# A change to a kernel

A Trainium2 kernel in Tile. Each change is traced through the code before it is run; then its result is given, and at the end why.

## The inputs

From the reference program:

~~~python
D_MODEL = 2048
BATCH = 1
SEQ = 512
DEPTH = 1
GRID_W = 64
CTX_LEN = 256
EPS = 1e-6
N_MOD = 6
RW_HEAD_DIM = 64
RW_WIDTH = D_MODEL // 2
RW_HEADS = RW_WIDTH // RW_HEAD_DIM
DECAY_LORA = 64
AAA_LORA = 64
GATE_LORA = 160
LNX_EPS = 64e-5
RW_STATE_COLS = 2 * RW_WIDTH + 2 * DECAY_LORA + 2 * AAA_LORA
RW_COLS = RW_STATE_COLS + RW_WIDTH + GATE_LORA
RET_WIDTH = D_MODEL - RW_WIDTH
RET_HEADS = 8
RET_HEAD_DIM = RET_WIDTH // RET_HEADS
RET_CHUNK = 128
ROPE_BASE = 10000.0
RET_STATE_COLS = 2 * RET_WIDTH
RET_COLS = 4 * RET_WIDTH
P_IN = RW_COLS + RET_COLS
D_MIX = RW_WIDTH + RET_WIDTH
D_FF = 5632
kernel_name = 'hybrid_rwkv7_retention_convglu_dit'
_first_inputs = setup_inputs
~~~

The reference program's inputs, by name, type and shape:

~~~text
x: float32 [1, 512, 2048]
c: float32 [1, 2048]
ctx: float32 [1, 256, 2048]
c_ctx: float32 [2048]
w_ada: float32 [1, 2048, 12288]
b_ada: float32 [1, 12288]
norm_pre_mix: float32 [1, 2048]
norm_post_mix: float32 [1, 2048]
norm_pre_ffn: float32 [1, 2048]
norm_post_ffn: float32 [1, 2048]
w_in: float32 [1, 2048, 7584]
rw_conv: float32 [1, 3, 3488]
rw_w0: float32 [1, 2, 1024]
rw_w_up: float32 [1, 2, 64, 1024]
rw_a0: float32 [1, 2, 1024]
rw_a_up: float32 [1, 2, 64, 1024]
rw_g_up: float32 [1, 160, 1024]
rw_k_k: float32 [1, 1024]
rw_k_a: float32 [1, 1024]
rw_r_k: float32 [1, 16, 64]
rw_lnx_w: float32 [1, 1024]
rw_lnx_b: float32 [1, 1024]
w_out: float32 [1, 2048, 2048]
ffn_w_gate: float32 [1, 2048, 5632]
ffn_w_up: float32 [1, 2048, 5632]
ffn_conv: float32 [1, 3, 3, 5632]
ffn_conv_b: float32 [1, 5632]
ffn_w_down: float32 [1, 5632, 2048]
~~~

## The kernel

This version passes the check below. Parts that the changes do not touch are left out, as marked.

~~~python
import math
from contextlib import ExitStack
import numpy as np
import concourse.bass as bass
from concourse import mybir
F32 = mybir.dt.float32
F32R = mybir.dt.float32r
AF = mybir.ActivationFunctionType
ALU = mybir.AluOpType
PSUM = bass.MemoryType.PSUM
DRAM = bass.MemoryType.DRAM
D = 2048
KT = D // 128
L = 512
LC = 256
NP = 8
NH = 8
NF = 44
NQ = 4
FQ = NF // NQ
CDEC = math.exp(-0.5)
T_WD, T_AD, T_K, T_V, T_R, T_G0, T_RK, T_RV, T_RQ, T_RG = 16, 17, 0, 8, 18, 26, 27, 35, 43, 51
PK_K, PK_A, PR_K, PLNW, PLNB, PW0, PA0, PNPRE, PNPOST, PFPRE, PFPOST, PCONV, PFCB, PFCW, PBADA = range(15)
PLEN = [NP, NP, NP, NP, NP, 2 * NP, 2 * NP, KT, KT, KT, KT, 28 * 3, NF, NF * 9, 96]
POFF = np.concatenate([[0], np.cumsum(PLEN)]).tolist()
NPAR = POFF[-1]
class Obj:
    pass
def flat(ap):
    return ap.rearrange("p s t -> p (s t)")
class Kernel:
    def __init__(self, tc, a, out):
        self.tc, self.nc, self.a, self.out = tc, tc.nc, a, out
        self.es = ExitStack()
    def pool(self, es, name, bufs=1, **kw):
        return es.enter_context(self.tc.tile_pool(name=name, bufs=bufs, **kw))
    def bank(self):
        return self.ps_rw.tile([128, 512], F32, name="bank")
    def gbank(self):
        return self.ps_g.tile([128, 512], F32, name="gbank")
    def cbank(self):
        return self.ps_c.tile([128, 512], F32, name="cbank" if self.ps_c is not self.ps_rw else "bank")
    def t2(self):
        return self.work.tile([128, 520], F32, name="t2", bufs=10)
    def t4(self):
        return self.work.tile([128, 1024], F32, name="t4", bufs=3)
    def t1(self):
        return self.work.tile([128, 256], F32, name="t1", bufs=2)
    def sv(self):
        return self.work.tile([128, 2, 2, 128], F32, name="sv", bufs=3)
    def w(self):
        return self.work.tile([128, 256], F32, name="w", bufs=3)
    def half(self, src, pool, bufs):
        nc = self.nc
        n, m = src.shape[1:]
        raw = self.wp.tile([128, 8, 128], F32, name="raw", bufs=2)
        nc.sync.dma_start(raw[:, 0:n, 0:m], src)
        hi = pool.tile([128, 8, 128], F32R, name="whi", bufs=bufs)
        lo = pool.tile([128, 8, 128], F32R, name="wlo", bufs=bufs)
        nc.scalar.copy(hi[:, 0:n, 0:m], raw[:, 0:n, 0:m])
        nc.vector.tensor_tensor(lo[:, 0:n, 0:m], raw[:, 0:n, 0:m], hi[:, 0:n, 0:m].bitcast(F32), op=ALU.subtract)
        return hi[:, :, 0:m], lo[:, :, 0:m]
    def weights(self, src, nk):
        for k0 in range(0, nk, 8):
            n = min(8, nk - k0)
            hi, lo = self.half(src[:, k0:k0 + n], self.wp, 2)
            for k in range(n):
                yield k0 + k, hi[:, k], lo[:, k]
    def gemm(self, src, nk, xh, xl):
        m = src.shape[2]
        ps = self.gbank()
        n = xh(0).shape[1]
        o = ps[0:m, 0:n]
        for k, hi, lo in self.weights(src, nk):
            self.nc.tensor.matmul(o, hi, xh(k), start=(k == 0), stop=False)
            self.nc.tensor.matmul(o, hi, xl(k), start=False, stop=False)
            self.nc.tensor.matmul(o, lo, xh(k), start=False, stop=(k == nk - 1))
        return o
    def split(self, src, hi, lo, bias=None):
        nc = self.nc
        if bias is None:
            nc.scalar.copy(hi, src)
            nc.vector.tensor_tensor(lo, src, hi.bitcast(F32), op=ALU.subtract)
        else:
            nc.scalar.activation(hi, src, AF.Identity, bias=bias)
            nc.vector.scalar_tensor_tensor(lo, src, bias, hi.bitcast(F32), op0=ALU.add, op1=ALU.subtract)
    def par(self, i, n=None):
        return self.prm[:, POFF[i]:POFF[i + 1]]
    def run(self):
        nc, a = self.nc, self.a
        with ExitStack() as es:
            self.cp = self.pool(es, "const")
            self.wp = self.pool(es, "weights")
            self.dr = self.pool(es, "dram", space=DRAM)
            self.setup()
            with ExitStack() as es1:
                self.keep = self.pool(es1, "keep")
                self.lo = [[self.keep.tile([128, n], F32, name=f"{c}{n}") for c in ("tw", "ta")] for n in (LC, L)]
                with ExitStack() as es2:
                    self.ps_g = self.pool(es2, "ps_g", bufs=3, space=PSUM)
                    self.ps_rw = self.ps_c = self.pool(es2, "ps_rw", bufs=5, space=PSUM)
                    self.xp = self.pool(es2, "x_lat", side="right", reuse_waits="tile")
                    with ExitStack() as es3:
                        self.xc = self.pool(es3, "x_ctx", side="right", reuse_waits="tile")
                        with ExitStack() as es4:
                            self.sp = self.pool(es4, "start", side="right", reuse_waits="tile")
                            self.start()
                        self.rcon = self.pool(es1, "rw_const")
                        self.rw_setup()
                        self.context_proj()
                    with ExitStack() as es3:
                        self.work = self.pool(es3, "work_ctx", reuse_waits="tile")
                        self.bw = self.work
                        self.context()
                        self.latent_proj_ret()
                    with ExitStack() as es3:
                        self.rp = self.pool(es3, "ret", reuse_waits="tile")
                        self.latent_gate()
                        for h in range(NH):
                            self.retention(h)
                            self.latent_proj_rw(h)
                with ExitStack() as es2:
                    self.ps_c = self.pool(es2, "ps_c", bufs=4, space=PSUM)
                    self.ps_rw = self.pool(es2, "ps_p", bufs=4, space=PSUM)
                    self.work = self.pool(es2, "work", reuse_waits="tile")
                    bw = [self.pool(es2, f"batch{i}", reuse_waits="tile") for i in range(2)]
                    self.bw = bw[0]
                    B = self.latent(0)
                    for p in range(NP):
                        self.rw_chain(B)
                        old = B
                        if p + 1 < NP:
                            self.bw = bw[(p + 1) % 2]
                            B = self.latent(p + 1)
                        self.rw_out(old)
                        self.ada_rest(p)
            self.ps_g = self.pool(es, "ps_g2", bufs=5, space=PSUM)
            self.ps_rw = self.pool(es, "ps_rw2", bufs=3, space=PSUM)
            with ExitStack() as es1:
                self.fp = self.pool(es1, "ffn_h", reuse_waits="tile")
                with ExitStack() as es2:
                    self.mp = self.pool(es2, "mix", side="right", reuse_waits="tile")
                    self.mix_out()
                with ExitStack() as es2:
                    self.qp = self.pool(es2, "ffn", reuse_waits="tile")
                    self.ffn()
    def const(self, name, pool=None, dtype=F32):
        src = self.a[name]
        t = (pool or self.cp).tile(list(src.shape), dtype, name="c_" + name)
        self.nc.sync.dma_start(t, src)
        return t
    def setup(self):
        nc = self.nc
# ... lines 154 to 157 left out
        self.ones = self.cp.tile([128, 128], F32, name="ones")
        nc.vector.memset(self.ones, 1.0)
        self.eps = self.cp.tile([128, 1], F32, name="eps")
        nc.vector.memset(self.eps, 1e-6)
        self.sc = self.cp.tile([128, KT, 32], F32, name="sc")
        nc.vector.memset(self.sc, 0.0)
        nc.scalar.activation(self.sc[:, :, 0:2], self.cc, AF.Silu)
        self.s1 = self.cp.tile([128, KT, 2], F32, name="s1")
        self.sh1 = self.cp.tile([128, KT, 2], F32, name="sh1")
        self.mod = self.cp.tile([128, 4, KT], F32, name="mod")
        self.conv_w = self.par(PCONV).rearrange("p (t w) -> p t w", w=3)
        self.states = self.dr.tile([NP, 64, 2, 128], F32, name="states")
        self.kv_c = self.dr.tile([2, NP, 128, LC], F32, name="kv_c")
        self.kvr = self.dr.tile([3, NP, 128, L], F32, name="kvr")
        self.ret_s = self.dr.tile([NH, 128, 2, 128], F32, name="ret_s")
        self.ret_t = self.dr.tile([4, NH, 128, L], F32, name="ret_t")
        self.o_mix = self.dr.tile([KT, 128, L], F32, name="o_mix")
    def rw_setup(self):
# ... lines 176 to 179 left out
        self.smask = self.const("smask", P)
        self.cmask = self.const("cmask", P)
        self.rdec = self.const("rdec", P)
        self.k_k, self.k_a, self.r_k = self.par(PK_K), self.par(PK_A), self.par(PR_K)
        self.lnx_w, self.lnx_b = self.par(PLNW), self.par(PLNB)
        self.kah = P.tile([128, NP], F32, name="kah")
        self.kam = P.tile([128, NP], F32, name="kam")
        self.w0h = P.tile([128, 2, NP], F32, name="w0h")
        self.a0h = P.tile([128, 2, NP], F32, name="a0h")
        nc.vector.tensor_scalar(self.kah, self.k_a, 0.5, None, op0=ALU.mult)
        nc.vector.tensor_scalar(self.kam, self.k_a, -0.5, 1.0, op0=ALU.mult, op1=ALU.add)
        nc.vector.tensor_scalar(self.w0h.rearrange("p d n -> p (d n)"), self.par(PW0), 0.5, None, op0=ALU.mult)
        nc.vector.tensor_scalar(self.a0h.rearrange("p d n -> p (d n)"), self.par(PA0), 0.5, None, op0=ALU.mult)
        self.eps12 = P.tile([128, 1], F32, name="eps12")
        nc.vector.memset(self.eps12, 1e-12)
        self.epslnx = P.tile([128, 1], F32, name="epslnx")
        nc.vector.memset(self.epslnx, 64e-5)
        self.sg0 = P.tile([128, L], F32, name="sg0")
        self.sg1 = P.tile([32, L], F32, name="sg1")
    def ada_block(self, pool, src, tag="ada", bufs=3):
        nc = self.nc
        ps = self.bank()
        for k0 in range(0, KT, 4):
            w = pool.tile([128, 4, 256], F32, name=tag, bufs=bufs)
            nc.sync.dma_start(w, src[:, k0:k0 + 4])
            for k in range(4):
                kt = k0 + k
                q = kt % 4
                nc.tensor.matmul(ps[32 * q:32 * q + 32, 0:256], self.sc[:, kt], w[:, k], start=(kt < 4), stop=(kt >= KT - 4))
        t = pool.tile([128, 256], F32, name=tag + "_t", bufs=2)
        nc.scalar.copy(t, ps[:, 0:256])
        pt = self.bank()
        for i in range(2):
            nc.tensor.matmul(pt[:, 2 * i:2 * i + 2], t[:, 128 * i:128 * i + 128], self.sel, start=True, stop=True)
        return pt
    def rstd(self, pool, ss, n, width, name):
        nc = self.nc
        r = pool.tile([128, n], F32, name=name)
        nc.scalar.activation(r, ss, AF.Sqrt, scale=1.0 / width, bias=self.eps)
        nc.vector.reciprocal(r, r)
        return r
    def start(self):
        nc, a, sp = self.nc, self.a, self.sp
        xs, rs = [], []
        for pool, name, n, tag in ((self.xc, "ctxT", LC, "cl"), (self.xp, "xT", L, "xl")):
            ps = self.gbank()
            raw = []
            for k in range(KT):
                t = pool.tile([128, n], F32, name=f"{tag}r{k}", tag=f"{tag}{k}")
                nc.sync.dma_start(t, a[name][:, k])
                sq = sp.tile([128, L], F32, name="sq", bufs=2)[:, 0:n]
                nc.scalar.activation(sq, t, AF.Square)
                nc.tensor.matmul(ps[:, 0:n], self.ones, sq, start=(k == 0), stop=(k == KT - 1))
                raw.append(t)
            xs.append(raw)
            rs.append(self.rstd(sp, ps[:, 0:n], n, D, f"r{n}"))
        b = self.par(PBADA).rearrange("p (m k) -> p m k", m=6)
        npre = self.par(PNPRE)
        tiles = (T_WD, T_AD, T_K, T_V)
        pl = [self.gbank() for _ in range(3)] + [self.bank()]
        pc = [self.bank() for _ in range(2)]
        self.xh, self.xl, self.xch, self.xcl = [], [], [], []
        def mod(k):
            pt = self.ada_block(sp, a["ada1"][k], bufs=5)
            nc.vector.tensor_scalar(self.sh1[:, k], pt[:, 0:2], b[:, 0, k:k + 1], None, op0=ALU.add)
            t = sp.tile([128, 2], F32, name="sc1", bufs=2)
            nc.vector.tensor_scalar(t, pt[:, 2:4], b[:, 1, k:k + 1], 1.0, op0=ALU.add, op1=ALU.add)
            nc.vector.tensor_scalar(self.s1[:, k], t, npre[:, k:k + 1], None, op0=ALU.mult)
            for i, (pool, n, c, his, los) in enumerate(((self.xc, LC, "c", self.xch, self.xcl), (self.xp, L, "x", self.xh, self.xl))):
                y = sp.tile([128, L], F32, name="y", bufs=2)[:, 0:n]
                nc.vector.scalar_tensor_tensor(y, xs[i][k], self.s1[:, k, 1 - i:2 - i], rs[i], op0=ALU.mult, op1=ALU.mult)
                his.append(pool.tile([128, n], F32R, name=f"{c}h{k}"))
                los.append(pool.tile([128, n], F32R, name=f"{c}l{k}", tag=f"{c}l{k}"))
                self.split(y, his[k], los[k], bias=self.sh1[:, k, 1 - i:2 - i])
        mod(0)
        for k in range(KT):
            if k % 8 == 0:
                ws = []
                for i, tile in enumerate(tiles):
                    j = (k // 8) * len(tiles) + i
                    ws.append(self.half(a["w_in"][tile][:, k:k + 8], *((sp, 4) if j % 6 >= 2 else (self.wp, 2))))
            if k + 1 < KT:
                mod(k + 1)
            for i in range(len(tiles)):
                hi, lo = (w[:, k % 8] for w in ws[i])
                for o, xh, xl, first, last in ((pl[i], self.xh[k], self.xl[k], True, True),
                                               (pc[i // 2][:, LC * (i % 2):LC * (i % 2) + LC], self.xch[k], self.xcl[k], i % 2 == 0, i % 2 == 1)):
                    nc.tensor.matmul(o, hi, xh, start=(first and k == 0), stop=False)
                    nc.tensor.matmul(o, hi, xl, start=False, stop=False)
                    nc.tensor.matmul(o, lo, xh, start=False, stop=(last and k == KT - 1))
        for ctx in (True, False):
            for i in range(2):
                self.lora(ctx, i, pc[0][:, LC * i:LC * i + LC] if ctx else pl[i])
            for i in range(2):
                self.rw_store(ctx, i, 0, pc[1][:, LC * i:LC * i + LC] if ctx else pl[2 + i])
    def proj(self, tile, ctx):
        src = self.a["w_g1"] if tile is None else self.a["w_in"][tile]
        if ctx:
            return self.gemm(src, KT, lambda k: self.xch[k], lambda k: self.xcl[k])
        return self.gemm(src, KT, lambda k: self.xh[k], lambda k: self.xl[k])
    def conv3(self, ps, out, ci):
        nc = self.nc
        m, n = out.shape
        w = self.conv_w[0:m, ci]
        nc.scalar.activation(out, ps, AF.Copy, scale=w[:, 1:2])
        nc.vector.scalar_tensor_tensor(out[:, 1:n], ps[:, 0:n - 1], w[:, 0:1], out[:, 1:n], op0=ALU.mult, op1=ALU.add)
        nc.vector.scalar_tensor_tensor(out[:, 0:n - 1], ps[:, 1:n], w[:, 2:3], out[:, 0:n - 1], op0=ALU.mult, op1=ALU.add)
    def ev(self):
        return self.keep.tile([128, L], F32, name="ev", bufs=2)
    def lora(self, ctx, i, ps):
        nc = self.nc
        n = LC if ctx else L
        dst = self.lo[0 if ctx else 1][i]
        if i == 1:
            self.conv3(ps, dst, T_AD)
        else:
            t = self.ev()[:, 0:n]
            self.conv3(ps, t, T_WD)
            nc.scalar.activation(dst, t, AF.Tanh)
    def rw_store(self, ctx, i, p, ps):
        t = self.ev()[:, 0:(LC if ctx else L)]
        self.conv3(ps, t, (T_K, T_V, T_R)[i] + p)
        self.nc.sync.dma_start(self.kv_c[i, p] if ctx else self.kvr[i, p], t)
    def context_proj(self):
        for p in range(1, NP):
            for i in range(2):
                self.rw_store(True, i, p, self.proj((T_K, T_V)[i] + p, True))
        for h in range(NH):
            self.ret_context(h)
    def rw_load(self, ctx, i, groups):
        t = self.bw.tile([128, 8, 64], F32, name="kvr"[i])
        for s0, n, p in groups:
            self.nc.sync.dma_start(flat(t[:, s0:s0 + n]), self.kv_c[i, p] if ctx else self.kvr[i, p])
        return t
    def context(self):
        for b in range(NP // 2):
            B = Obj()
            B.groups = [(0, 4, 2 * b), (4, 4, 2 * b + 1)]
            B.r, B.first = None, True
            B.k, B.v = (self.rw_load(True, i, B.groups) for i in range(2))
            B.tw = lambda d, s0, n: self.lo[0][0][64 * d:64 * d + 64]
            B.ta = lambda d, s0, n: self.lo[0][1][64 * d:64 * d + 64]
            self.rw_prep(B)
            self.rw_chain(B)
    def latent_proj_ret(self):
        nc = self.nc
        for h in range(NH):
            for i, tile in enumerate((T_RK, T_RV, T_RQ, T_RG)):
                t = self.ev()
                nc.scalar.activation(t, self.proj(tile + h, False), AF.Silu if i == 3 else AF.Copy)
                nc.sync.dma_start(self.ret_t[i, h], t)
    def latent_gate(self):
        nc = self.nc
        for tile, m, ci, dst in ((T_G0, 128, T_G0, self.sg0), (None, 32, 27, self.sg1)):
            t = self.ev()[0:m]
            self.conv3(self.proj(tile, False), t, ci)
            nc.scalar.activation(dst, t, AF.Sigmoid)
    def latent_proj_rw(self, p):
        for i in range(3):
            if p or i == 2:
                self.rw_store(False, i, p, self.proj((T_K, T_V, T_R)[i] + p, False))
    def latent(self, p):
        B = Obj()
        B.groups = [(0, 8, p)]
        B.first = False
        B.k, B.v, B.r = (self.rw_load(False, i, B.groups) for i in range(3))
        B.tw = lambda d, s0, n: self.lo[1][0][64 * d:64 * d + 64]
        B.ta = lambda d, s0, n: self.lo[1][1][64 * d:64 * d + 64]
        self.rw_prep(B)
        return B
    def ret_context(self, h):
        nc = self.nc
# ... lines 352 to 356 left out
        nc.scalar.copy(v, pv)
        pt = self.bank()
        for c in range(2):
            nc.tensor.transpose(pt[:, c * 128:(c + 1) * 128], k[:, c * 128:(c + 1) * 128], self.ident)
            nc.tensor.transpose(pt[:, (2 + c) * 128:(3 + c) * 128], v[:, c * 128:(c + 1) * 128], self.ident)
        vt = self.xc.tile([128, 256], F32, name="rcv", bufs=1)
        nc.scalar.copy(vt, pt[:, 256:512])
        kt = self.xc.tile([128, 512], F32, name="rck", bufs=1)
        for c in range(2):
            for d in range(2):
                nc.vector.tensor_scalar(kt[:, (2 * d + c) * 128:(2 * d + c + 1) * 128], pt[:, c * 128:(c + 1) * 128],
                                        self.rdec[:, h, 2 * d + c:2 * d + c + 1], None, op0=ALU.mult)
        ps = self.bank()
        for d in range(2):
            for c in range(2):
# ... lines 372 to 376 left out
    def retention(self, h):
        nc, a, rp = self.nc, self.a, self.rp
        if h == 0:
            self.rope = rp.tile([128, 4, L], F32, name="rope")
            nc.sync.dma_start(self.rope, a["rope"])
        dec = rp.tile([128, 896], F32, name="dec", bufs=2)
        nc.sync.dma_start(dec, a["rtab"][h])
        gam = rp.tile([128, 2, L], F32, name="gam", bufs=2)
        nc.sync.dma_start(gam, a["rgam"][h:h + 1].broadcast_to([128, 2, L]))
        st = rp.tile([128, 2, 128], F32, name="rst", bufs=2)
        nc.sync.dma_start(st, self.ret_s[h])
        def ld(i, name):
            t = rp.tile([128, L], F32, name=name, bufs=2)
            nc.sync.dma_start(t, self.ret_t[i, h])
            return t
        v, g = ld(1, "rv"), ld(3, "rg")
        rot = []
        for j, i in enumerate((2, 0)):
            x = ld(i, "rx")
            xs = rp.tile([128, L], F32, name="rxs", bufs=2)
# ... lines 397 to 399 left out
            y = rp.tile([128, L], F32, name="rot", bufs=4)
            nc.vector.tensor_tensor(y, x, self.rope[:, 2 * j], op=ALU.mult)
            t = rp.tile([128, L], F32, name="rtmp", bufs=2)
# ... lines 403 to 406 left out
        qd = rp.tile([128, 2, L], F32, name="qd", bufs=2)
        nc.gpsimd.tensor_tensor(qd[:, 0], q, gam[:, 0], op=ALU.mult)
        nc.gpsimd.tensor_tensor(qd[:, 1], q, gam[:, 1], op=ALU.mult)
        pv = self.bank()
        for c in range(4):
            nc.tensor.transpose(pv[:, c * 128:(c + 1) * 128], v[:, c * 128:(c + 1) * 128], self.ident)
        vt = rp.tile([128, 4, 128], F32, name="rvt", bufs=2)
        nc.scalar.copy(flat(vt), pv)
        pr = []
        for c in range(4):
            ps = self.bank()
            nc.tensor.matmul(ps, k[:, c * 128:(c + 1) * 128], q, start=True, stop=True)
            t = rp.tile([128, L], F32, name="prob", bufs=4)
            nc.vector.tensor_tensor(t, ps, dec[:, 384 - 128 * c:896 - 128 * c], op=ALU.mult)
            pr.append(t)
        py = self.gbank()
        for c in range(4):
            nc.tensor.matmul(py, vt[:, c], pr[c], start=(c == 0), stop=False)
        for d in range(2):
            nc.tensor.matmul(py, st[:, d], qd[:, d], start=False, stop=(d == 1))
        sq = rp.tile([128, L], F32, name="rsq", bufs=2)
        nc.scalar.activation(sq, py, AF.Square)
        pn = self.bank()
        nc.tensor.matmul(pn, self.ones, sq, start=True, stop=True)
        sd = rp.tile([128, L], F32, name="rsd", bufs=2)
        nc.scalar.activation(sd, pn, AF.Sqrt, scale=1.0 / 128, bias=self.eps)
        nc.vector.reciprocal(sd, sd)
        o = rp.tile([128, L], F32, name="ro", bufs=2)
        nc.vector.tensor_tensor(o, py, sd, op=ALU.mult)
        nc.vector.tensor_tensor(o, o, g, op=ALU.mult)
        nc.sync.dma_start(self.o_mix[NP + h], o)
    def ada_rest(self, p):
        nc = self.nc
        if p == 0:
            self.ap = self.work
        b = self.par(PBADA).rearrange("p (m k) -> p m k", m=6)
        for i in range(4 * p, 4 * p + 4):
            m, j = divmod(i, KT // 2)
            pt = self.ada_block(self.ap, self.a["ada2"][m, j], bufs=2)
            nc.vector.tensor_tensor(self.mod[:, m, 2 * j:2 * j + 2], pt[:, 0:4:2], b[:, 2 + m, 2 * j:2 * j + 2], op=ALU.add)
        if p < NP - 1:
            return
        nc.vector.tensor_tensor(self.mod[:, 0], self.mod[:, 0], self.par(PNPOST), op=ALU.mult)
        nc.vector.scalar_tensor_tensor(self.mod[:, 2], self.mod[:, 2], 1.0, self.par(PFPRE), op0=ALU.add, op1=ALU.mult)
        nc.vector.tensor_tensor(self.mod[:, 3], self.mod[:, 3], self.par(PFPOST), op=ALU.mult)
    def mix_out(self):
        nc, a, mp = self.nc, self.a, self.mp
        oh, ol = [], []
        for k in range(KT):
            t = mp.tile([128, L], F32, name="om", bufs=2)
            nc.sync.dma_start(t, self.o_mix[k])
            h, l = self.fp.tile([128, L], F32R, name=f"hh{k}"), self.fp.tile([128, L], F32R, name=f"hl{k}")
# ... lines 459 to 461 left out
        acc = mp.tile([128, L], F32, name="acc")
        ys = []
        for c in range(KT):
            ps = self.gemm(a["w_out"][c], KT, lambda k: oh[k], lambda k: ol[k])
            y = mp.tile([128, L], F32, name=f"y{c}")
# ... lines 467 to 469 left out
        ps = self.bank()
        nc.tensor.matmul(ps, self.ones, acc, start=True, stop=True)
        r = self.rstd(mp, ps, L, D, "r1")
        self.x1 = self.dr.tile([KT, 128, L], F32, name="x1")
        acc2 = mp.tile([128, L], F32, name="acc2")
        for c in range(KT):
            x = mp.tile([128, L], F32, name="xin", bufs=3)
# ... lines 477 to 481 left out
        ps = self.bank()
        nc.tensor.matmul(ps, self.ones, acc2, start=True, stop=True)
        r = self.rstd(mp, ps, L, D, "r2")
        self.hh = [self.fp.tile([128, L], F32R, name=f"hh{k}") for k in range(KT)]
        self.hl = [self.fp.tile([128, L], F32R, name=f"hl{k}") for k in range(KT)]
        for c in range(KT):
            t = mp.tile([128, L], F32, name="ht", bufs=3)
            nc.vector.scalar_tensor_tensor(t, ys[c], self.mod[:, 2, c:c + 1], r, op0=ALU.mult, op1=ALU.mult)
            self.split(t, self.hh[c], self.hl[c], bias=self.mod[:, 1, c:c + 1])
    def add_square(self, pool, acc, src, first):
        nc = self.nc
        if first:
            nc.scalar.activation(acc, src, AF.Square)
        else:
            sq = pool.tile([128, L], F32, name="sqs", bufs=2)
            nc.scalar.activation(sq, src, AF.Square)
            nc.vector.tensor_tensor(acc, acc, sq, op=ALU.add)
    def ffn(self):
# ... lines 500 to 503 left out
        for i in range(2):
            gpad = qp.tile([128, 10, 66], F32, name=f"grid{i}")
            nc.gpsimd.memset(gpad, 0.0)
            grids.append(gpad)
        yacc = [qp.tile([128, L], F32, name=f"yf{c}") for c in range(KT)]
        xh, xl = (lambda k: self.hh[k]), (lambda k: self.hl[k])
        ss = qp.tile([128, L], F32, name="ss")
        for q in range(NQ):
            dh = [qp.tile([128, L], F32R, name=f"dh{j}") for j in range(FQ)]
            dl = [qp.tile([128, L], F32R, name=f"dl{j}") for j in range(FQ)]
            for j in range(FQ):
# ... lines 515 to 518 left out
                acc = qp.tile([128, 8, 64], F32, name="cacc", bufs=2)
# ... lines 520 to 523 left out
                s = qp.tile([128, L], F32, name="sil", bufs=2)
                nc.scalar.activation(s, flat(acc), AF.Silu)
                pu = self.gemm(a["w_up_ffn"][f], KT, xh, xl)
                hid = qp.tile([128, L], F32, name="hid", bufs=2)
                nc.vector.tensor_tensor(hid, pu, s, op=ALU.mult)
                self.split(hid, dh[j], dl[j])
            for c in range(KT):
# ... lines 531 to 535 left out
                if q == NQ - 1:
                    self.add_square(qp, ss, yacc[c], c == 0)
        ps = self.bank()
        nc.tensor.matmul(ps, self.ones, ss, start=True, stop=True)
        r = self.rstd(qp, ps, L, D, "r3")
        for c in range(KT):
            x = qp.tile([128, L], F32, name="xres", bufs=3)
# ... lines 543 to 546 left out
    def rw_prep(self, B):
        nc, work = self.nc, self.work
        ctx = B.r is None
        B.up = {}
        for s0, n, p in B.groups:
            B.up[p] = work.tile([128, 4, 128], F32, name="up", bufs=2)
            nc.sync.dma_start(B.up[p], self.a["ups"][p])
        sq = self.t2()
        for s0, n, p in B.groups:
            nc.scalar.activation(sq[:, s0 * 64:(s0 + n) * 64], flat(B.k[:, s0:s0 + n]), AF.Square, scale=self.k_k[:, p:p + 1])
        ps = self.bank()
        nc.tensor.matmul(ps, self.ones_blk, sq[:, 0:512], start=True, stop=True)
        n1 = self.t2()
        nc.scalar.activation(n1[:, 0:512], ps, AF.Sqrt, bias=self.eps12)
        n2 = self.t2()
        nc.vector.reciprocal(n2[:, 0:512], n1[:, 0:512])
        B.kkn = work.tile([128, 8, 64], F32, name="kkn")
# ... lines 564 to 566 left out
        B.rt = self.bw.tile([128, 2, 8, 128], F32, name="rt")
        B.vt = self.bw.tile([128, 8, 128], F32, name="vt")[64:128]
        pv = self.bank()
        for j in range(4):
            nc.tensor.transpose(pv[:, j * 128:(j + 1) * 128], flat(B.v[:, 2 * j:2 * j + 2]), self.ident)
# ... lines 572 to 575 left out
        for d in range(2):
            pz = self.bank()
            for s0, n, p in B.groups:
                nc.tensor.matmul(pz[:, s0 * 64:(s0 + n) * 64], B.up[p][64 * d:64 * d + 64, 0], B.tw(d, s0, n),
                                 start=True, stop=True)
            s = self.t2()
            sv3 = s.rearrange("p (s t) -> p s t", t=65)
            z = 0 if d == 0 else 64
            nc.gpsimd.memset(sv3[:, :, z:z + 1], 0.0)
            sv = sv3[:, :, 1 - d:65 - d]
# ... lines 586 to 589 left out
            B.sw.append(s)
            pz = self.bank()
            for s0, n, p in B.groups:
                nc.tensor.matmul(pz[:, s0 * 64:(s0 + n) * 64], B.up[p][64 * d:64 * d + 64, 1], B.ta(d, s0, n),
                                 start=True, stop=True)
            a = self.t2()
            for s0, n, p in B.groups:
                nc.scalar.activation(a[:, s0 * 64:(s0 + n) * 64], pz[:, s0 * 64:(s0 + n) * 64], AF.Tanh, bias=self.a0h[:, d, p:p + 1], scale=0.5)
            B.sa.append(a)
        B.xa, B.bkt = [], []
        B.nt = work.tile([128, 16, 64], F32, name="nt")
        B.lc = self.bw.tile([64, 8, 2, 2], F32, name="lc")
# ... lines 602 to 605 left out
    def rw_dir(self, B, d):
        nc, work = self.nc, self.work
        ctx = B.r is None
        c = self.t2()
        s = B.sw[d]
        if d == 0:
            nc.vector.tensor_tensor_scan(c, self.smask, s, 0.0, op0=ALU.mult, op1=ALU.add)
        else:
            nc.vector.tensor_tensor_scan(c[:, ::-1], self.smask, s[:, ::-1], 0.0, op0=ALU.mult, op1=ALU.add)
        lam, ilam = self.t2(), self.t2()
        nc.scalar.activation(lam, c, AF.Exp, scale=-CDEC / 2)
        nc.scalar.activation(ilam, c, AF.Exp, scale=CDEC / 2)
        lv, iv = lam.rearrange("p (s t) -> p s t", t=65), ilam.rearrange("p (s t) -> p s t", t=65)
        linc, lprev = lv[:, :, 1 - d:65 - d], lv[:, :, d:64 + d]
        iinc = iv[:, :, 1 - d:65 - d]
        lend = lv[:, :, 64] if d == 0 else lv[:, :, 0]
        for s0, n, p in B.groups:
            o = B.lc[:, s0:s0 + n, d] if d == 0 else B.lc[:, s0:s0 + n, d][:, ::-1]
            for h in range(2):
                nc.gpsimd.tensor_copy(o[:, :, h], lend[64 * h:64 * h + 64, s0:s0 + n])
        a = B.sa[d]
        u = self.t2()
        for s0, n, p in B.groups:
            sl = slice(s0 * 64, (s0 + n) * 64)
            nc.scalar.activation(u[:, sl], a[:, sl], AF.Identity, scale=self.kah[:, p:p + 1], bias=self.kam[:, p:p + 1])
        kd = self.t2()
        kdv = kd[:, 0:512].rearrange("p (s t) -> p s t", t=64)
        nc.vector.tensor_tensor(kd[:, 0:512], u[:, 0:512], flat(B.k), op=ALU.mult)
        if not ctx:
            if d == 0:
                B.kd = kd
            else:
                nc.gpsimd.tensor_tensor(B.kd[:, 0:512], B.kd[:, 0:512], kd[:, 0:512], op=ALU.add)
        bk = self.t4().rearrange("p (s c) -> p s c", c=128)
        nc.vector.tensor_tensor(bk[:, :, 64:128], kdv, iinc, op=ALU.mult)
        b = self.t2()
        nc.vector.scalar_tensor_tensor(b[:, 0:512], a[:, 0:512], 1.0, flat(B.kkn), op0=ALU.add, op1=ALU.mult)
        nc.vector.scalar_tensor_tensor(bk[:, :, 0:64], b[:, 0:512].rearrange("p (s t) -> p s t", t=64), -0.5, iinc, op0=ALU.mult, op1=ALU.mult)
        W = 64 if ctx else 128
        xa = self.bw.tile([128, 8, 2, W], F32, name=f"xa{d}")
        B.xa.append(xa)
        own = xa[:, :, 0]
        nc.vector.tensor_tensor(own[:, :, 0:64], B.kkn, lprev, op=ALU.mult)
        if not ctx:
            nc.vector.tensor_tensor(own[:, :, 64:128], B.r, linc, op=ALU.mult)
        bkt = self.bw.tile([128, 8, 128], F32, name=f"bkt{d}")
        B.bkt.append(bkt)
        for q in range(2):
            pt = self.bank()
            for j in range(4):
                nc.tensor.transpose(pt[:, j * 128:(j + 1) * 128], bk[:, 4 * q + j], self.ident)
            nc.scalar.copy(flat(bkt[:, 4 * q:4 * q + 4]), pt)
        nc.vector.tensor_copy(xa[0:64, :, 1], xa[64:128, :, 0])
        ns = 512 // W
# ... lines 660 to 662 left out
        for q in range(8 // ns):
            sl = slice(q * ns, (q + 1) * ns)
            banks = []
            for h in range(2):
                pg = self.bank()
                hr = slice(64 * h, 64 * h + 64)
                for j in range(ns):
                    nc.tensor.matmul(pg[:, j * W:(j + 1) * W], bk[hr, q * ns + j], own[hr, q * ns + j], start=True, stop=True)
                banks.append(pg)
            for h in range(2):
                pv = banks[h].rearrange("p (u c) -> p u c", c=W)
                nc.vector.tensor_tensor(nt[:, sl, h], pv[0:64, :, 0:64], mask[0:64, None, 0:64].broadcast_to([64, ns, 64]), op=ALU.mult)
                if not ctx:
                    nc.vector.tensor_tensor(rb[:, sl, h], pv[0:64, :, 64:128], mask[0:64, None, 64:128].broadcast_to([64, ns, 64]), op=ALU.mult)
                nc.vector.tensor_tensor(xa[64:128, sl, h], pv[64:128], mask[64:128, None, :].broadcast_to([64, ns, W]), op=ALU.mult)
    def rw_solve(self, B):
        nc, work = self.nc, self.work
        z = self.t4()
        for d in range(2):
            rows = slice(64 * d, 64 * d + 64)
            src = B.nt[rows].rearrange("p u (a t) -> p t a u", a=2)
            dst = z[rows].rearrange("p (i j) -> p i j" if d == 0 else "p (j i) -> p i j", i=32)
            nc.vector.transpose(dst.rearrange("p i (a u) -> p i a u", a=2), src)
        zz = z.rearrange("p (i j) -> p i j", i=32)
# ... lines 687 to 692 left out
        B.tt = B.rt.rearrange("p d s (h c) -> p d (s h) c", h=2)
        tx = self.t4().rearrange("p (u c) -> p u c", c=64)
        for d in range(2):
            rows = slice(64 * d, 64 * d + 64)
            byi, byj = z[rows].rearrange("p (i j) -> p i j", i=32), z[rows].rearrange("p (i j) -> p j i", i=32)
            first, other = (byi, byj) if d == 0 else (byj, byi)
            for src, dst in ((first, B.tt[64:128, d]), (other, tx[rows])):
                nc.vector.transpose(dst.rearrange("p u (a t) -> p t a u", a=2), src.rearrange("p t (a u) -> p t a u", a=2))
        c0, c1 = slice(0, 32), slice(32, 64)
        for d in range(2):
            lo, hi = slice(64, 96), slice(96, 128)
            er, ec, pr, oc = (lo, c1, hi, c0) if d == 0 else (hi, c0, lo, c1)
            xr = slice(0, 32) if d == 0 else slice(96, 128)
            p1 = self.bank()
            for u in range(16):
                nc.tensor.matmul(p1[pr, u * 32:(u + 1) * 32], B.nt[xr, u, ec], tx[xr, u, oc], start=True, stop=True)
            v1 = self.t2()
            nc.scalar.copy(v1[pr, 0:512], p1[pr])
            p2 = self.bank()
            for u in range(16):
                nc.tensor.matmul(p2[er, u * 32:(u + 1) * 32], v1[pr, u * 32:(u + 1) * 32], B.tt[pr, d, u, ec], start=True, stop=True)
            nc.gpsimd.memset(B.tt[pr, d, :, oc], 0.0)
            nc.scalar.copy(B.tt[er, d, :, ec], p2[er].rearrange("p (u c) -> p u c", c=32))
    def rw_chain(self, B):
        nc, work = self.nc, self.work
        ctx = B.r is None
        if not ctx:
            B.yb = work.tile([128, 8, 128], F32, name="yb")
        cur = {}
        def load(st, slots, first):
            sv = self.sv()
            for d in range(2):
                nc.gpsimd.tensor_copy(sv[64:128, :, d], B.vt[:, slots[d]][:, None, :].broadcast_to([64, 2, 128]))
            return sv
        nsteps = B.groups[0][1]
        for i in range(nsteps):
            for s0, n, p in B.groups:
                st = s0 + i
                slots = (st, s0 + n - 1 - i)
                if i == 0:
                    sv = load(st, slots, True)
                    if B.first:
                        nc.gpsimd.memset(sv[0:64, 0], 0.0)
                    else:
                        nc.sync.dma_start(sv[0:64, 0], self.states[p])
                else:
                    sv = cur[p]
                pw = self.cbank()
# ... lines 741 to 752 left out
                last = i == nsteps - 1
                if not (last and not ctx):
                    pn = self.cbank()
                    for d in range(2):
# ... lines 757 to 761 left out
                    if last:
                        dst = self.w().rearrange("p (d c) -> p d c", d=2)[0:64]
                    else:
                        nx = load(st + 1, (slots[0] + 1, slots[1] - 1), False)
                        cur[p] = nx
                        dst = nx[0:64, 0]
                    nc.vector.tensor_tensor(dst.rearrange("p d (h c) -> p (d h) c", h=2), t.rearrange("p (u c) -> p u c", c=64),
                                            B.lc[:, st].rearrange("p d h -> p (d h)")[:, :, None].broadcast_to([64, 4, 64]), op=ALU.mult)
                    if last:
                        nc.sync.dma_start(self.states[p], dst)
                if not ctx:
                    py = self.cbank()
                    for d in range(2):
                        rb = B.rt[0:64, d].rearrange("p s (h c) -> p s h c", h=2)
                        for h in range(2):
                            o = py[64 * d:64 * d + 64, h * 64:h * 64 + 64]
                            nc.tensor.matmul(o, B.xa[d][:, slots[d], h, 64:128], sv[:, 0, d, h * 64:h * 64 + 64], start=True, stop=False)
                            nc.tensor.matmul(o, rb[:, slots[d], h], sv[0:64, 1, d, h * 64:h * 64 + 64], start=False, stop=True)
                    for d in range(2):
                        r = slice(64 * d, 64 * d + 64)
                        nc.scalar.copy(B.yb[r, slots[d]], py[r, 0:128])
    def rw_out(self, B):
        nc = self.nc
        p = B.groups[0][2]
        py = self.bank()
        for c in range(8):
            nc.tensor.matmul(py[:, c * 64:(c + 1) * 64], B.yb[:, c], self.ident2, start=True, stop=True)
        y = self.t2()[:, 0:512]
        nc.scalar.copy(y, py)
        pc = self.bank()
        nc.tensor.matmul(pc, self.centre, y, start=True, stop=True)
        sq = self.t2()[:, 0:512]
        nc.scalar.activation(sq, pc, AF.Square)
        pvar = self.bank()
        nc.tensor.matmul(pvar, self.ones_blk, sq, start=True, stop=True)
        sd = self.t2()[:, 0:512]
        nc.scalar.activation(sd, pvar, AF.Sqrt, scale=1.0 / 64, bias=self.epslnx)
        rs = self.t2()[:, 0:512]
        nc.vector.reciprocal(rs, sd)
        yn = self.t2()[:, 0:512]
        nc.vector.scalar_tensor_tensor(yn, pc, self.lnx_w[:, p:p + 1], rs, op0=ALU.mult, op1=ALU.mult)
        bt = self.t2()[:, 0:512]
        nc.vector.scalar_tensor_tensor(bt, B.kd[:, 0:512], self.r_k[:, p:p + 1], flat(B.r), op0=ALU.mult, op1=ALU.mult)
        pb = self.bank()
        nc.tensor.matmul(pb, self.ones_blk, bt, start=True, stop=True)
        bv = self.t2()[:, 0:512]
        nc.vector.tensor_tensor(bv, pb, flat(B.v), op=ALU.mult)
        y3 = self.t2()[:, 0:512]
        nc.vector.scalar_tensor_tensor(y3, yn, self.lnx_b[:, p:p + 1], bv, op0=ALU.add, op1=ALU.add)
        pg = self.bank()
        nc.tensor.matmul(pg, B.up[p][:, 2], self.sg0, start=True, stop=False)
        nc.tensor.matmul(pg, B.up[p][0:32, 3], self.sg1, start=False, stop=True)
        o = self.t2()[:, 0:512]
        nc.vector.tensor_tensor(o, y3, pg, op=ALU.mult)
        nc.sync.dma_start(self.o_mix[p], o)
def _constants():
    f = np.float32
    c = {}
    c["ident"] = np.eye(128, dtype=f)
    c["ident2"] = np.concatenate([np.eye(64)] * 2).astype(f)
    ob = np.kron(np.eye(2), np.ones((64, 64))).astype(f)
    c["ones_blk"] = ob
    c["centre"] = (np.eye(128) - ob / 64).astype(f)
    sel = np.zeros((128, 2), f)
    for q in range(4):
        sel[32 * q, 0] = sel[32 * q + 1, 1] = 1.0
    c["sel"] = sel
    m = np.ones((8, 65), f)
    m[:, 0] = 0
    c["smask"] = np.ascontiguousarray(np.broadcast_to(m.reshape(1, 520), (128, 520)))
    i = np.arange(64)
    cm = np.zeros((128, 2, 128), f)
    for d, (s, t) in enumerate(((i[:, None], i[None]), (i[None], i[:, None]))):
        cm[:, d, 0:64] = np.tile(s < t, (2, 1))
        cm[:, d, 64:] = np.tile(s <= t, (2, 1))
    c["cmask"] = cm
    lg = np.log(1.0 - 2.0 ** (-5.0 - np.arange(NH, dtype=np.float64)))
    pos = np.arange(LC, dtype=np.float64)
    sc = 128.0 ** -0.5
    rd = np.zeros((128, NH, 4), f)
    for h in range(NH):
        fwd, bwd = np.exp((LC - 1 - pos) * lg[h]) * sc, np.exp(pos * lg[h]) * sc
        for k in range(2):
            rd[:, h, k] = fwd[128 * k:128 * k + 128]
            rd[:, h, 2 + k] = bwd[128 * k:128 * k + 128]
    c["rdec"] = rd
    x = np.abs(np.arange(896)[None, :] - 384 - np.arange(128)[:, None])
    c["rtab"] = np.exp(x[None] * lg[:, None, None]).astype(f)
    n = np.arange(L, dtype=np.float64)
    c["rgam"] = np.stack([np.exp((n + 1)[None] * lg[:, None]), np.exp((L - n)[None] * lg[:, None])], 1).astype(f)
    inv = 10000.0 ** (-np.arange(32, dtype=np.float64) / 32)
    t = np.arange(L)
    ar, ac = inv[:, None] * (t // 64)[None], inv[:, None] * (t % 64)[None]
    cos = np.concatenate([np.cos(ar)] * 2 + [np.cos(ac)] * 2)
    sin = np.concatenate([-np.sin(ar), np.sin(ar), -np.sin(ac), np.sin(ac)])
    c["rope"] = np.stack([cos, sin, cos * sc, sin * sc], 1).astype(f)
    return c
def _layout(i):
    def cols(w):
        k, n = w.shape
        return np.ascontiguousarray(w.reshape(k // 128, 128, n // 128, 128).transpose(2, 1, 0, 3))
    def vec(v):
        return v.reshape(-1, 128).T
    a = {}
    a["xT"] = np.ascontiguousarray(i["x"][0].T.reshape(KT, 128, L).transpose(1, 0, 2))
# ... lines 867 to 891 left out
    a["prm"] = np.ascontiguousarray(np.concatenate(parts, 1))
    return a
def kernel(**inputs):
    import concourse.bacc as bacc
# ... lines 896 to 900 left out
    aps = {k: nc.dram_tensor(k, v.shape, mybir.dt.from_np(v.dtype), kind="ExternalInput").ap() for k, v in arrays.items()}
    out = nc.dram_tensor("out", (128, KT, L), F32, kind="ExternalOutput").ap()
    with tile.TileContext(nc) as tc:
        Kernel(tc, aps, out).run()
    r = run_bass_kernel_spmd(nc, [arrays], core_ids=[0])
    return np.ascontiguousarray(r.results[0]["out"].transpose(1, 0, 2).reshape(1, D, L).transpose(0, 2, 1))
~~~

## The check

Each version is built for the chip and then run in the instruction-level simulator with its race detector on. The run must end, and the outputs must be finite and agree with the reference within bounds. A version can fail by a data race, a semaphore race, a deadlock, NaN or inf, wrong values, a read of memory that it has not written, or a refusal by the build. The simulator fills memory that was never written with NaN and refuses most reads of bytes that still belong to an earlier tile. Tile gives a tile its slot at its first write; tiles of one tag take their slots in the order in which the code first writes them, while other ready work may be reordered; a deadlock over slots is found when the kernel is built. The race detector takes semaphore waits and drains, with what follows from them, as order. Queue order serves between TensorE's matmuls and transposes, except in the row-tile case below; on another engine it does not order a compute instruction's write after an earlier compute instruction's read, whatever the distance. It also counts as data races, when nothing orders them, two engines on one PSUM bank and 32-partition quadrant, reads included; two matmuls from different row tiles of one tiling mode into one bank and quadrant; and two Pool instructions in which different Q7 cores both read or both write the same 16 partitions, the cores being counted from each operand's start partition. A wait on an engine's compute instruction covers its earlier compute instructions. Most reads of SBUF or PSUM bytes last written under another tensor's name are refused, padding included.

## Change 1, to the kernel above

~~~diff
--- before.py
+++ after.py
@@ -41,9 +41,11 @@
     def cbank(self):
         return self.ps_c.tile([128, 512], F32, name="cbank" if self.ps_c is not self.ps_rw else "bank")
     def t2(self):
-        return self.work.tile([128, 520], F32, name="t2", bufs=10)
+        return self.work.tile([128, 520], F32, name="t2", bufs=9)
+    def o2(self):
+        return self.work.tile([128, 512], F32, name="o2", bufs=4)
     def t4(self):
-        return self.work.tile([128, 1024], F32, name="t4", bufs=3)
+        return self.work.tile([128, 1024], F32, name="t4", bufs=2)
     def t1(self):
         return self.work.tile([128, 256], F32, name="t1", bufs=2)
     def sv(self):
@@ -120,8 +122,9 @@
                             self.retention(h)
                             self.latent_proj_rw(h)
                 with ExitStack() as es2:
-                    self.ps_c = self.pool(es2, "ps_c", bufs=4, space=PSUM)
-                    self.ps_rw = self.pool(es2, "ps_p", bufs=4, space=PSUM)
+                    self.ps_c = self.pool(es2, "ps_c", bufs=3, space=PSUM)
+                    self.ps_rw = self.pool(es2, "ps_p", bufs=3, space=PSUM)
+                    self.ps_g = self.pool(es2, "ps_m", bufs=2, space=PSUM)
                     self.work = self.pool(es2, "work", reuse_waits="tile")
                     bw = [self.pool(es2, f"batch{i}", reuse_waits="tile") for i in range(2)]
                     self.bw = bw[0]
@@ -198,7 +201,7 @@
         self.sg1 = P.tile([32, L], F32, name="sg1")
     def ada_block(self, pool, src, tag="ada", bufs=3):
         nc = self.nc
-        ps = self.bank()
+        ps = self.gbank()
         for k0 in range(0, KT, 4):
             w = pool.tile([128, 4, 256], F32, name=tag, bufs=bufs)
             nc.sync.dma_start(w, src[:, k0:k0 + 4])
@@ -208,7 +211,7 @@
                 nc.tensor.matmul(ps[32 * q:32 * q + 32, 0:256], self.sc[:, kt], w[:, k], start=(kt < 4), stop=(kt >= KT - 4))
         t = pool.tile([128, 256], F32, name=tag + "_t", bufs=2)
         nc.scalar.copy(t, ps[:, 0:256])
-        pt = self.bank()
+        pt = self.gbank()
         for i in range(2):
             nc.tensor.matmul(pt[:, 2 * i:2 * i + 2], t[:, 128 * i:128 * i + 128], self.sel, start=True, stop=True)
         return pt
@@ -783,35 +786,35 @@
     def rw_out(self, B):
         nc = self.nc
         p = B.groups[0][2]
-        py = self.bank()
+        py = self.gbank()
         for c in range(8):
             nc.tensor.matmul(py[:, c * 64:(c + 1) * 64], B.yb[:, c], self.ident2, start=True, stop=True)
-        y = self.t2()[:, 0:512]
+        y = self.o2()[:, 0:512]
         nc.scalar.copy(y, py)
-        pc = self.bank()
+        pc = self.gbank()
         nc.tensor.matmul(pc, self.centre, y, start=True, stop=True)
-        sq = self.t2()[:, 0:512]
+        sq = self.o2()[:, 0:512]
         nc.scalar.activation(sq, pc, AF.Square)
-        pvar = self.bank()
+        pvar = self.gbank()
         nc.tensor.matmul(pvar, self.ones_blk, sq, start=True, stop=True)
-        sd = self.t2()[:, 0:512]
+        sd = self.o2()[:, 0:512]
         nc.scalar.activation(sd, pvar, AF.Sqrt, scale=1.0 / 64, bias=self.epslnx)
-        rs = self.t2()[:, 0:512]
+        rs = self.o2()[:, 0:512]
         nc.vector.reciprocal(rs, sd)
-        yn = self.t2()[:, 0:512]
+        yn = self.o2()[:, 0:512]
         nc.vector.scalar_tensor_tensor(yn, pc, self.lnx_w[:, p:p + 1], rs, op0=ALU.mult, op1=ALU.mult)
-        bt = self.t2()[:, 0:512]
+        bt = self.o2()[:, 0:512]
         nc.vector.scalar_tensor_tensor(bt, B.kd[:, 0:512], self.r_k[:, p:p + 1], flat(B.r), op0=ALU.mult, op1=ALU.mult)
-        pb = self.bank()
+        pb = self.gbank()
         nc.tensor.matmul(pb, self.ones_blk, bt, start=True, stop=True)
-        bv = self.t2()[:, 0:512]
+        bv = self.o2()[:, 0:512]
         nc.vector.tensor_tensor(bv, pb, flat(B.v), op=ALU.mult)
-        y3 = self.t2()[:, 0:512]
+        y3 = self.o2()[:, 0:512]
         nc.vector.scalar_tensor_tensor(y3, yn, self.lnx_b[:, p:p + 1], bv, op0=ALU.add, op1=ALU.add)
-        pg = self.bank()
+        pg = self.gbank()
         nc.tensor.matmul(pg, B.up[p][:, 2], self.sg0, start=True, stop=False)
         nc.tensor.matmul(pg, B.up[p][0:32, 3], self.sg1, start=False, stop=True)
-        o = self.t2()[:, 0:512]
+        o = self.o2()[:, 0:512]
         nc.vector.tensor_tensor(o, y3, pg, op=ALU.mult)
         nc.sync.dma_start(self.o_mix[p], o)
 def _constants():
~~~

### Trace

1. The hunks in order.
   - `t2` in `self.work`: 10 slots to 9. New tag `o2`: [128, 512] F32, 4 slots. `t4`: 3 slots to 2.
   - `run`, latent scope: `ps_c` 4 to 3 banks, `ps_p` 4 to 3 banks, new pool `ps_m` with 2 banks bound to `self.ps_g`.
   - `ada_block`: `ps` moves from `bank()` to `gbank()`.
   - `ada_block`: `pt` moves from `bank()` to `gbank()`.
   - `rw_out`: `py, pc, pvar, pb, pg` move to `gbank()`, and the nine `t2` temporaries become `o2`.

2. Space. In the latent scope, PSUM takes 3 + 3 + 2 = 8 banks, which matches the eight banks per partition the Trainium skill gives. In SBUF, per partition, `t2` loses 2080 bytes, `t4` loses 4096 and `o2` adds 4 × 2048 = 8192, so `work` grows by 2016 bytes. `work_ctx` writes no `o2` in the printed lines and shrinks by 6176 bytes. The total cannot be formed from the printed lines, and the growth is small.

3. `t2` with 9 slots: can a later tile wait on one held by an earlier one for ever? Long holds in `latent(p+1)`: the old `B.kd`, read last by `rw_out(old)`. Then `s` and `a` for both d are written, giving a0, s1, a1 and s0. In `rw_dir(0)`, `c` is the sixth tile; s0 frees after the scan, and c frees after `lam` and `ilam`. At `kd`, the held tiles are old kd, a0, s1, a1, lam, ilam, u, kd = 8. At `b`, u has been read, so 8 again. In `rw_dir(1)`, the peak is old kd, kd0, a1, lam, ilam, u, kd1 = 7. The printed lines need 8 of 9. Lines 564 to 566 and 586 to 589 are left out; if they use a short-lived `t2`, it falls before this peak. Nothing printed cycles.

4. `t4` with 2 slots. `bk` of d=0 is read by the transposes and the Gram matmuls of its own `rw_dir`, so it ends there; `bk` of d=1 likewise. `rw_solve` holds `z` and `tx` together, which is 2. Lines 687 to 692 are left out. The printed lines close at 2.

5. `rw_out` on two `ps_m` banks. `py` ends with `nc.scalar.copy(y, py)`. `pc` is read by the Square and again by `yn`, so it spans `pvar`: 2 held. `pvar` ends with `sd`. `pb` takes the bank of `pvar`, `bv` ends it, and `pg` takes a free one. The chain sd, rs, yn needs no third bank, so it does not block.
   `o2`: y ends at the `centre` matmul, sq at the `ones_blk` matmul, sd at the reciprocal, rs at `yn`. Then yn, bt, bv give 3, and yn, bv, y3 give 3. y3 and o give 2. Four slots suffice.

6. `ada_block` from `ada_rest`. `ps` is read by the copy to `t`, then `pt` is written and read by the add into `self.mod`. At most two banks are held, and `rw_out` precedes it in code order with every tile finite in life. It closes there.

7. `ada_block` has another caller: `mod(k)` in `start`, with `pt = self.ada_block(sp, a["ada1"][k], bufs=5)`. There `self.ps_g` is `self.pool(es2, "ps_g", bufs=3, space=PSUM)` and `ps_rw` has 5 banks. `start` also has `pl = [self.gbank() for _ in range(3)] + [self.bank()]` and `pc = [self.bank() for _ in range(2)]`. Before the change, `ps_rw` carried pl[3], pc[0], pc[1] and the two tiles of `ada_block`: 3 + 2 = 5. After it, the `gbank` tag must carry pl[0..2] and both `ada_block` tiles, 5 tiles on 3 slots. Does the timing of first writes rescue this?

8. First writes of `gbank`, by hand.
   - Statistics: one tile for ctxT and one for xT, each released once `rstd` has read it. Held after: 0.
   - The `tile()` calls of `pl` take no slot.
   - `mod(0)`: `ps`, then `pt`. `pt` is last read by the `sh1` and `t` instructions; both banks go free.
   - k=0: `if k + 1 < KT: mod(k + 1)` runs `mod(1)`, again two tiles that finish.
   - k=0, the i loop: the matmuls with `start=(first and k == 0)` first write pl[0], pl[1], pl[2]. Held: 3 of 3.
   - k=1: `mod(2)` comes before the projection matmuls, and its `ps` needs a `gbank` slot for `nc.tensor.matmul(ps[32 * q:...` . None is free.

9. When does a pl bank go free? pl[0] and pl[1] are read by `self.lora(ctx, i, ... else pl[i])`, pl[2] by `self.rw_store(ctx, i, 0, ... else pl[2 + i])`, all after the loop over k. Each such read needs the finished accumulation, whose last matmul has k = 15, and the k = 2 matmuls already need `self.xh[2]` and `self.xl[2]`.

10. Who writes `xh[2]`? `self.split(y, his[k], los[k], bias=self.sh1[:, k, 1 - i:2 - i])` inside `mod(2)`. It reads `sh1[:, 2]`, which is `pt[:, 0:2]` plus the table, and `y` reads `s1[:, 2]` from `pt[:, 2:4]`. `pt` comes from `t`, a copy of `ps`. So mod(2)'s `ps` waits for a pl bank, the pl bank waits for the matmuls of k = 2 to 15, and those wait for `mod(2)`. The cycle is closed.

11. Could reordering of ready work break it? Moving `ps` of `mod(2)` ahead of pl[0] is barred by the first-write order of one tag. Even if that order were relaxed, it would be the scheduler departing from the stated rule. The other accumulators, pl[3] and pc, sit in `ps_rw` and now leave two of its 5 banks idle, but a `gbank` tile cannot take a slot from another pool. Lines left out of `start`: none appear within the loop, so the decision rests on printed lines.

12. Remaining places. The latent `ps_p` at 3 banks: `rw_dir` holds two Gram banks at once, `rw_solve` holds p1 then p2; it closes. `ps_c` at 3: lines 741 to 752 and 757 to 761 are left out, though the printed `pw`, `pn`, `py` are three. After es2, `self.ps_g` is rebound to `ps_g2` before `mix_out`, so no stale pool is used.

13. Weighing. The only fault found is the slot cycle in `start`, present on every schedule that keeps the first-write order of `gbank`, and at the very beginning of the kernel. It precedes any numeric or race result, since slots are given when the kernel is built. The space growth of 2016 bytes is an unresolved minor risk. The forecast is a deadlock over PSUM slots: three accumulators hold all three `gbank` slots while `mod(2)` needs one.

Verdict before the run: it deadlocks (chance of passing: 3 in 100).

### Result

The version deadlocked.

~~~text
DeadlockException: Deadlock detected!
Tile gbank_423 (needed by I-426, InstMatmult from kernel.py::211) is waiting for a slot of tag 'gbank' (without tag= or offset=, a tile's tag is its name) of pool 'ps_g' (bufs=3); all of that tag's slots are held by gbank_277, gbank_278, gbank_279.
Tile ada_500 (needed by I-501, InstDMACopy from kernel.py::207) is waiting for a slot of tag 'ada' (without tag= or offset=, a tile's tag is its name) of pool 'start' (bufs=5); all of that tag's slots are held by ada_424, ada_430, ada_436, ada_442, ada_494.
Tile raw_1518 (needed by I-1519, InstDMACopy from kernel.py::59) is waiting for a slot of tag 'raw' (without tag= or offset=, a tile's tag is its name) of pool 'weights' (bufs=2); all of that tag's slots are held by raw_925, raw_931.
Tile whi_927 (needed by I-929, InstTensorCopy from kernel.py::62) is waiting for a slot of tag 'whi' (without tag= or offset=, a tile's tag is its name) of pool 'weights' (bufs=2); all of that tag's slots are held by whi_331, whi_337.
If the tiles on a line above must be live at the same time, raise bufs= for their tag or give some of them another tag.
  line 906, in kernel: with tile.TileContext(nc) as tc:
~~~

## Trying a fix

Steps 7 to 10 found this: gbank_423 is the `ps` of `mod(2)`, and gbank_277 to 279 are pl[0..2]. The ada, raw and whi lines are the queue behind it. A repair must supply `start` with `bank()` for both `ada_block` tiles, leaving `ada_rest` on `ps_m`.

~~~diff
--- before.py
+++ after.py
@@ -200,7 +200,8 @@
         self.sg0 = P.tile([128, L], F32, name="sg0")
         self.sg1 = P.tile([32, L], F32, name="sg1")
-    def ada_block(self, pool, src, tag="ada", bufs=3):
-        nc = self.nc
-        ps = self.gbank()
+    def ada_block(self, pool, src, tag="ada", bufs=3, bank=None):
+        nc = self.nc
+        bank = bank or self.bank
+        ps = bank()
         for k0 in range(0, KT, 4):
             w = pool.tile([128, 4, 256], F32, name=tag, bufs=bufs)
@@ -212,5 +213,5 @@
         t = pool.tile([128, 256], F32, name=tag + "_t", bufs=2)
         nc.scalar.copy(t, ps[:, 0:256])
-        pt = self.gbank()
+        pt = bank()
         for i in range(2):
             nc.tensor.matmul(pt[:, 2 * i:2 * i + 2], t[:, 128 * i:128 * i + 128], self.sel, start=True, stop=True)
@@ -446,5 +447,5 @@
         for i in range(4 * p, 4 * p + 4):
             m, j = divmod(i, KT // 2)
-            pt = self.ada_block(self.ap, self.a["ada2"][m, j], bufs=2)
+            pt = self.ada_block(self.ap, self.a["ada2"][m, j], bufs=2, bank=self.gbank)
             nc.vector.tensor_tensor(self.mod[:, m, 2 * j:2 * j + 2], pt[:, 0:4:2], b[:, 2 + m, 2 * j:2 * j + 2], op=ALU.add)
         if p < NP - 1:
~~~

`start` returns to the allocation that passed: three accumulators in `ps_g`, and pl[3], two pc tiles and two ada tiles on the five banks of `ps_rw`. The latent scope keeps its 3 + 3 + 2 split, where `rw_out` and `ada_rest` hold at most two `ps_m` banks. Left-out lines could still need a third `t4` or a fourth `cbank`, and `work` grows by 2016 bytes. Both look unlikely to bind, so a pass is expected. Chance of passing: 86 in 100.

The patched version passed the check.

The run confirms that the slot cycle in `start` is gone and that 3 + 3 + 2 banks, `t2` at 9 and `t4` at 2 all build; no hunk ran alone, and nothing ran on a chip. The patch cures the fault for the check and gives up only `gbank()` inside `start`. "A repair must supply `start` with `bank()`" is too strong: by the printed counts, one `gbank` and three `bank` tiles for `pl` also fit.

## Why change 1 failed

The rule comes from the message: tiles that live together must not exceed the `bufs` of their tag. Before the change `ada_block` used `bank()`, where pl[3] and the two pc tiles hold 3 of the 5 slots of `ps_rw` and leave two for `ps` and `pt`. Only the latent scope got a new pool.

On a chip. The build stops while the instructions are being ordered, so no program exists and nothing reaches a chip.

The trace in hindsight. Steps 7 to 10 decided it. Step 7 counts `ps` and `pt` of one `ada_block` as two tiles that `gbank` must carry together; `pt` is first written after `ps` has been copied to `t`, so four tiles at once is the least need, which is still one more than the three slots. Step 5 likewise counts `bt` beside `bv`, though the matmul into `pb` has read `bt` before `bv` is written; its peak of 3 still holds. Step 3 holds on the printed lines. Steps 3, 4 and 12 could not see the left-out lines; the patched version keeps `t2` at 9, `t4` at 2 and `ps_c` and `ps_p` at 3 banks each, and it passes, so those lines need no more. The growth of `work` in step 2 fits as well.

To carry over. When a shared helper such as `ada_block` is moved to another tag, recount that tag's live tiles against `bufs` at every caller, including scopes where the tag's pool was not resized.
